# Final RMS norm of the second block: token sums on partitions, square root and reciprocal, and a broadcast back through the tensor engine

A Trainium2 kernel in raw Bass, reviewed for correctness before it was run.

## The reference

~~~python
import jax, jax.numpy as jnp
from jax import lax
import numpy as np
D_MODEL = 2048
BATCH = 1
SEQ = 256
DEPTH = 1
PLE_DIM = 256
MIX_WIDTH = D_MODEL
HG_KEY = 128
HG_VAL = 128
HG_WIDTH = MIX_WIDTH // 2
HG_HEADS = HG_WIDTH // HG_KEY
ATT_HEAD_DIM = 128
ATT_WIDTH = MIX_WIDTH - HG_WIDTH
ATT_HEADS = ATT_WIDTH // ATT_HEAD_DIM
DILATED_BRANCHES = ((128, 1), (512, 4), (2048, 16))
ATT_BLOCK = 128
CHUNK = 64
D_FF = 5632
CONV_WIDTH = 3
EPS = 1e-6
IN_SIZES = (HG_WIDTH, HG_WIDTH, HG_WIDTH, HG_WIDTH, ATT_WIDTH, ATT_WIDTH, ATT_WIDTH)
IN_COLS = sum(IN_SIZES)
def rms_norm(x, w):
    x32 = x.astype(jnp.float32)
    y = x32 * lax.rsqrt(jnp.mean(x32 * x32, axis=-1, keepdims=True) + EPS)
    return (y * w.astype(jnp.float32)).astype(x.dtype)
def hgrn2_mixer(q_raw, f_raw, i_raw, g_raw, lb, norm_w):
    B, S, _ = q_raw.shape
    f32 = jnp.float32
    q = jax.nn.silu(q_raw.astype(f32)).reshape(B, S, HG_HEADS, HG_KEY)
    lbh = lb.astype(f32).reshape(HG_HEADS, HG_KEY)
    f = lbh + (1.0 - lbh) * jax.nn.sigmoid(f_raw.astype(f32).reshape(B, S, HG_HEADS, HG_KEY))
    k = 1.0 - f
    logf = jnp.log(f)
    v = i_raw.astype(f32).reshape(B, S, HG_HEADS, HG_VAL)
    n_chunks = S // CHUNK
    def to_chunks(t):
        return t.reshape(B, n_chunks, CHUNK, HG_HEADS, t.shape[-1]).transpose(1, 0, 3, 2, 4)
    qc, kc, vc = to_chunks(q), to_chunks(k), to_chunks(v)
    bc = jnp.cumsum(to_chunks(logf), axis=3)
    causal = jnp.tril(jnp.ones((CHUNK, CHUNK), dtype=bool))
    def step(state, xs):
        qt, kt, vt, bt = xs
        inter = jnp.einsum('bhck,bhkv->bhcv', qt * jnp.exp(bt), state)
        rel = bt[:, :, :, None, :] - bt[:, :, None, :, :]
        decay = jnp.exp(jnp.where(causal[:, :, None], rel, -jnp.inf))
        scores = jnp.einsum('bhtk,bhsk,bhtsk->bhts', qt, kt, decay)
        intra = jnp.einsum('bhts,bhsv->bhtv', scores, vt)
        b_last = bt[:, :, -1, :]
        new_state = jnp.exp(b_last)[..., None] * state + jnp.einsum(
            'bhsk,bhsv->bhkv', kt * jnp.exp(b_last[:, :, None, :] - bt), vt)
        return new_state, inter + intra
    s0 = jnp.zeros((B, HG_HEADS, HG_KEY, HG_VAL), f32)
    _, oc = lax.scan(step, s0, (qc, kc, vc, bc))
    o = oc.transpose(1, 0, 3, 2, 4).reshape(B, S, HG_HEADS, HG_VAL)
    o = o * lax.rsqrt(jnp.mean(o * o, axis=-1, keepdims=True) + EPS)
    o = o.reshape(B, S, HG_WIDTH) * norm_w.astype(f32) * jax.nn.silu(g_raw.astype(f32))
    return o.astype(q_raw.dtype)
def dilated_branch(q, k, v, window, dilation):
    B, Sp, H, E = q.shape
    span = window // dilation
    nb = Sp // dilation // ATT_BLOCK
    def to_blocks(t):
        return t.reshape(B, nb, ATT_BLOCK, dilation, H, E).transpose(0, 3, 4, 1, 2, 5)
    def with_prev(t):
        prev = jnp.pad(t[:, :, :, :-1], ((0, 0), (0, 0), (0, 0), (1, 0), (0, 0), (0, 0)))
        return jnp.concatenate([prev, t], axis=4)
    qb = to_blocks(q)
    kw, vw = with_prev(to_blocks(k)), with_prev(to_blocks(v))
    s = jnp.einsum('brhnqe,brhnke->brhnqk', qb, kw) * (E ** -0.5)
    qi = jnp.arange(ATT_BLOCK)[:, None]
    kj = jnp.arange(2 * ATT_BLOCK)[None, :]
    dist = ATT_BLOCK + qi - kj
    blk = jnp.arange(nb)[:, None, None]
    valid = (dist >= 0) & (dist <= span) & ((blk > 0) | (kj >= ATT_BLOCK)[None])
    s = jnp.where(valid, s, -jnp.inf)
    lse = jax.nn.logsumexp(s, axis=-1)
    o = jnp.einsum('brhnqk,brhnke->brhnqe', jnp.exp(s - lse[..., None]), vw)
    o = o.transpose(0, 3, 4, 1, 2, 5).reshape(B, Sp, H, E)
    lse = lse.transpose(0, 3, 4, 1, 2).reshape(B, Sp, H)
    return o, lse
def dilated_attention_mixer(q_raw, k_raw, v_raw):
    B, S, _ = q_raw.shape
    unit = ATT_BLOCK * max(d for _, d in DILATED_BRANCHES)
    Sp = -(-S // unit) * unit
    def prep(t):
        t = t.astype(jnp.float32).reshape(B, S, ATT_HEADS, ATT_HEAD_DIM)
        return jnp.pad(t, ((0, 0), (0, Sp - S), (0, 0), (0, 0)))
    q, k, v = prep(q_raw), prep(k_raw), prep(v_raw)
    branches = [dilated_branch(q, k, v, w, d) for w, d in DILATED_BRANCHES]
    outs = jnp.stack([o for o, _ in branches])
    lses = jnp.stack([l for _, l in branches])
    wts = jax.nn.softmax(lses, axis=0)
    o = jnp.einsum('nbsh,nbshe->bshe', wts, outs)[:, :S]
    return o.reshape(B, S, ATT_WIDTH).astype(q_raw.dtype)
def conv_gated_mlp(u, w_up, conv_w, conv_b, w_down):
    S = u.shape[1]
    up = u @ w_up
    pad = jnp.pad(up, ((0, 0), (CONV_WIDTH - 1, 0), (0, 0)))
    up = conv_b + sum(pad[:, j:j + S] * conv_w[j] for j in range(CONV_WIDTH))
    gate, val = jnp.split(up, 2, axis=-1)
    return (jax.nn.gelu(gate, approximate=True) * val) @ w_down
def first_inputs(seed: int = 0) -> dict:
    key = jax.random.key(seed)
    ks = jax.random.split(key, 20)
    f32 = jnp.float32
    def nrm(k, shape, scale):
        return jax.random.normal(k, shape, f32) * scale
    def gain(k, shape):
        return 1.0 + 0.05 * jax.random.normal(k, shape, f32)
    L = DEPTH
    return {
        'x': nrm(ks[0], (BATCH, SEQ, D_MODEL), 1.0),
        'p': nrm(ks[1], (DEPTH, BATCH, SEQ, PLE_DIM), 1.0),
        'ln_mix_pre': gain(ks[2], (L, D_MODEL)),
        'w_in': nrm(ks[3], (L, D_MODEL, IN_COLS), D_MODEL ** -0.5),
        'lb_logits': nrm(ks[4], (L, HG_WIDTH), 0.1),
        'hgrn_norm': gain(ks[5], (L, HG_WIDTH)),
        'w_out': nrm(ks[6], (L, MIX_WIDTH, D_MODEL), MIX_WIDTH ** -0.5),
        'ln_mix_post': gain(ks[7], (L, D_MODEL)),
        'ln_ffn_pre': gain(ks[8], (L, D_MODEL)),
        'w_up': nrm(ks[9], (L, D_MODEL, 2 * D_FF), D_MODEL ** -0.5),
        'conv_w': nrm(ks[10], (L, CONV_WIDTH, 2 * D_FF), CONV_WIDTH ** -0.5),
        'conv_b': nrm(ks[11], (L, 2 * D_FF), 0.02),
        'w_down': nrm(ks[12], (L, D_FF, D_MODEL), D_FF ** -0.5),
        'ln_ffn_post': gain(ks[13], (L, D_MODEL)),
        'w_pe': nrm(ks[14], (L, PLE_DIM, D_MODEL), PLE_DIM ** -0.5),
        'w_pg': nrm(ks[15], (L, D_MODEL, D_MODEL), D_MODEL ** -0.5),
    }
def first_block(x, p, ln_mix_pre, w_in, lb_logits, hgrn_norm, w_out, ln_mix_post,
              ln_ffn_pre, w_up, conv_w, conv_b, w_down, ln_ffn_post, w_pe, w_pg):
    lb_all = jnp.cumsum(jax.nn.softmax(lb_logits.astype(jnp.float32), axis=0), axis=0)
    lb_all = lb_all - lb_all[0]
    split_at = [int(c) for c in np.cumsum(IN_SIZES)[:-1]]
    h = x
    for l in range(DEPTH):
        u = rms_norm(h, ln_mix_pre[l])
        hq, hf, hi, hg, aq, ak, av = jnp.split(u @ w_in[l], split_at, axis=-1)
        o_rec = hgrn2_mixer(hq, hf, hi, hg, lb_all[l], hgrn_norm[l])
        o_att = dilated_attention_mixer(aq, ak, av)
        mixed = jnp.concatenate([o_rec, o_att], axis=-1) @ w_out[l]
        h = h + rms_norm(mixed, ln_mix_post[l])
        y = conv_gated_mlp(rms_norm(h, ln_ffn_pre[l]), w_up[l], conv_w[l], conv_b[l], w_down[l])
        h = h + rms_norm(y, ln_ffn_post[l])
        h = h + (p[l] @ w_pe[l]) * jax.nn.sigmoid(h @ w_pg[l])
    return h
MEM_LEN = 256
HEAD_DIM = 128
N_CONV_GROUPS = 4
CONV_W = N_CONV_GROUPS * HEAD_DIM
CONV_K = 31
N_FOX_HEADS = 8
FOX_W = N_FOX_HEADS * HEAD_DIM
N_MEM_HEADS = 4
MEM_W = N_MEM_HEADS * HEAD_DIM
MIX_W = CONV_W + FOX_W + MEM_W
Q_BLOCK = 128
FORGET_BIAS_INIT = 2.0
SPLITS = (
    CONV_W,
    2 * CONV_W,
    3 * CONV_W,
    3 * CONV_W + FOX_W,
    3 * CONV_W + 2 * FOX_W,
    3 * CONV_W + 3 * FOX_W,
    3 * CONV_W + 3 * FOX_W + N_FOX_HEADS,
    3 * CONV_W + 4 * FOX_W + N_FOX_HEADS,
    3 * CONV_W + 4 * FOX_W + N_FOX_HEADS + MEM_W,
)
D_IN = 3 * CONV_W + 4 * FOX_W + N_FOX_HEADS + 2 * MEM_W
def rmsnorm(x, g):
    xf = x.astype(jnp.float32)
    y = xf * lax.rsqrt(jnp.mean(xf * xf, axis=-1, keepdims=True) + EPS)
    return (y * g.astype(jnp.float32)).astype(x.dtype)
def layernorm(x, g, b):
    xf = x.astype(jnp.float32)
    mu = jnp.mean(xf, axis=-1, keepdims=True)
    var = jnp.mean(jnp.square(xf - mu), axis=-1, keepdims=True)
    y = (xf - mu) * lax.rsqrt(var + EPS)
    return (y * g.astype(jnp.float32) + b.astype(jnp.float32)).astype(x.dtype)
def causal_depthwise_conv(u, w, b):
    y = lax.conv_general_dilated(
        u, w[:, None, :], window_strides=(1,), padding=[(CONV_K - 1, 0)],
        dimension_numbers=('NWC', 'WIO', 'NWC'), feature_group_count=u.shape[-1])
    return y + b
def fox_attention(q, k, v, logf):
    B, S, H, Dh = q.shape
    nb = S // Q_BLOCK
    cT = jnp.cumsum(logf, axis=1).transpose(0, 2, 1)
    qb = q.reshape(B, nb, Q_BLOCK, H, Dh).transpose(1, 0, 2, 3, 4)
    cb = cT.reshape(B, H, nb, Q_BLOCK).transpose(2, 0, 1, 3)
    k_pos = jnp.arange(S)
    scale = Dh ** -0.5
    def block(args):
        i, qi, ci = args
        s = jnp.einsum('bqhd,bkhd->bhqk', qi, k).astype(jnp.float32) * scale
        bias = ci[..., :, None] - cT[..., None, :]
        q_pos = i * Q_BLOCK + jnp.arange(Q_BLOCK)
        mask = k_pos[None, :] <= q_pos[:, None]
        s = jnp.where(mask, s + bias, -jnp.inf)
        p = jax.nn.softmax(s, axis=-1).astype(v.dtype)
        return jnp.einsum('bhqk,bkhd->bqhd', p, v)
    out = lax.map(block, (jnp.arange(nb), qb, cb))
    return out.transpose(1, 0, 2, 3, 4).reshape(B, S, H * Dh)
def memory_attention(q, mk, mv):
    B, S, H, Dh = q.shape
    s = jnp.einsum('bshd,bmhd->bhsm', q, mk).astype(jnp.float32) * (Dh ** -0.5)
    p = jax.nn.softmax(s, axis=-1).astype(mv.dtype)
    return jnp.einsum('bhsm,bmhd->bshd', p, mv).reshape(B, S, H * Dh)
def second_inputs(seed: int = 0) -> dict:
    key = jax.random.key(seed)
    ks = jax.random.split(key, 16)
    n = jax.random.normal
    f32 = jnp.float32
    return {
        "x": n(ks[0], (BATCH, SEQ, D_MODEL), f32),
        "mem": n(ks[1], (BATCH, MEM_LEN, D_MODEL), f32),
        "norm_g": 1.0 + 0.05 * n(ks[2], (DEPTH, D_MODEL), f32),
        "mem_norm_g": 1.0 + 0.05 * n(ks[3], (DEPTH, D_MODEL), f32),
        "w_in": n(ks[4], (DEPTH, D_MODEL, D_IN), f32) * D_MODEL ** -0.5,
        "b_f": FORGET_BIAS_INIT + 0.1 * n(ks[5], (DEPTH, N_FOX_HEADS), f32),
        "conv_w": n(ks[6], (DEPTH, CONV_K, CONV_W), f32) * CONV_K ** -0.5,
        "conv_b": 0.02 * n(ks[7], (DEPTH, CONV_W), f32),
        "conv_ln_g": 1.0 + 0.05 * n(ks[8], (DEPTH, CONV_W), f32),
        "conv_ln_b": 0.02 * n(ks[9], (DEPTH, CONV_W), f32),
        "w_conv_pw": n(ks[10], (DEPTH, CONV_W, CONV_W), f32) * CONV_W ** -0.5,
        "w_mem_kv": n(ks[11], (DEPTH, D_MODEL, 2 * MEM_W), f32) * D_MODEL ** -0.5,
        "w_out": n(ks[12], (DEPTH, MIX_W, D_MODEL), f32) * MIX_W ** -0.5,
        "final_g": 1.0 + 0.05 * n(ks[13], (D_MODEL,), f32),
    }
def second_block(x, mem, norm_g, mem_norm_g, w_in, b_f, conv_w, conv_b, conv_ln_g,
              conv_ln_b, w_conv_pw, w_mem_kv, w_out, final_g):
    B, S, _ = x.shape
    for l in range(DEPTH):
        h = rmsnorm(x, norm_g[l])
        proj = h @ w_in[l]
        (cv_a, cv_b, cv_gate, fq, fk, fv, f_logit, fox_gate,
         mq, mem_gate) = jnp.split(proj, SPLITS, axis=-1)
        u = cv_a * jax.nn.sigmoid(cv_b)
        u = causal_depthwise_conv(u, conv_w[l], conv_b[l])
        u = jax.nn.silu(layernorm(u, conv_ln_g[l], conv_ln_b[l]))
        y_conv = (u @ w_conv_pw[l]) * jax.nn.silu(cv_gate)
        logf = jax.nn.log_sigmoid(f_logit.astype(jnp.float32) + b_f[l].astype(jnp.float32))
        shp = (B, S, N_FOX_HEADS, HEAD_DIM)
        y_fox = fox_attention(fq.reshape(shp), fk.reshape(shp), fv.reshape(shp), logf)
        y_fox = y_fox * jax.nn.silu(fox_gate)
        mkv = rmsnorm(mem, mem_norm_g[l]) @ w_mem_kv[l]
        mk, mv = jnp.split(mkv, 2, axis=-1)
        mshp = (B, mem.shape[1], N_MEM_HEADS, HEAD_DIM)
        y_mem = memory_attention(mq.reshape(B, S, N_MEM_HEADS, HEAD_DIM),
                                 mk.reshape(mshp), mv.reshape(mshp))
        y_mem = y_mem * jax.nn.silu(mem_gate)
        y = jnp.concatenate([y_conv, y_fox, y_mem], axis=-1)
        x = x + y @ w_out[l]
    return rmsnorm(x, final_g)
def setup_inputs(seed=0):
    out = dict(first_inputs(seed))
    for name, value in second_inputs(seed + 1).items():
        if name != "x":
            out[name + "_2"] = value
    return out
def reference(
    x, p, ln_mix_pre, w_in, lb_logits, hgrn_norm, w_out, ln_mix_post, ln_ffn_pre, w_up, conv_w,
    conv_b, w_down, ln_ffn_post, w_pe, w_pg, mem_2, norm_g_2, mem_norm_g_2, w_in_2, b_f_2,
    conv_w_2, conv_b_2, conv_ln_g_2, conv_ln_b_2, w_conv_pw_2, w_mem_kv_2, w_out_2, final_g_2,
):
    x = first_block(
        x, p, ln_mix_pre, w_in, lb_logits, hgrn_norm, w_out, ln_mix_post, ln_ffn_pre, w_up,
        conv_w, conv_b, w_down, ln_ffn_post, w_pe, w_pg,
    )
    return second_block(
        x, mem_2, norm_g_2, mem_norm_g_2, w_in_2, b_f_2, conv_w_2, conv_b_2, conv_ln_g_2,
        conv_ln_b_2, w_conv_pw_2, w_mem_kv_2, w_out_2, final_g_2,
    )
_drawn_inputs = setup_inputs
def setup_inputs(seed=0):
    import zlib
    import numpy as np
    out = dict(_drawn_inputs(seed))
    spreads = {}
    factors = {'conv_b': 3.489,
     'mem_2': 3.391,
     'norm_g_2': 4.972,
     'mem_norm_g_2': 8.0,
     'b_f_2': 64.0,
     'conv_b_2': 39.043,
     'conv_ln_g_2': 42.152,
     'conv_ln_b_2': 171.871,
     'w_mem_kv_2': 3.228}
    for name, (base, spread) in spreads.items():
        noise = np.random.default_rng([zlib.crc32(name.encode()), seed]).standard_normal(out[name].shape)
        drawn = base * np.exp(spread * noise) if base else spread * noise
        out[name] = __import__('jax').numpy.asarray(drawn.astype(out[name].dtype))
    for name, factor in factors.items():
        out[name] = (out[name] * factor).astype(out[name].dtype)
    return out
~~~

## The kernel before

This version passed the check below.

Parts that the change does not touch are left out, as marked.

~~~python
from contextlib import ExitStack
import numpy as np
import concourse.bass as bass
from concourse import mybir
F32 = mybir.dt.float32
F32R = mybir.dt.float32r
BF16 = mybir.dt.bfloat16
U8 = mybir.dt.uint8
ALU = mybir.AluOpType
ACT = mybir.ActivationFunctionType
AX_X = mybir.AxisListType.X
P = 128
T = 256
D = 2048
KT = D // P
HEADS = 8
MEM_HEADS = 4
GROUPS = 4
TAPS = 31
FF = 5632
FT = FF // P
DOWN_CELLS = 11
BW = KT * P
NS = 4
EPS = 1e-6
SCALE = float(P) ** -0.5
LEVELS = 8
PARTS = 3
FOX_ROWS = 2 * PARTS * HEADS
QUARTERS = 4
WARM = 11
MASKED = -1e30
G_MIX, U_MIX = 0, 0
G_OUT, U_OUT = 60, 60
G_FILL, U_FILL = 76, 76
G_UP, U_UP = 80, 80
G_DOWN, U_DOWN = 168, 168
G_PE = 232
G_AHEAD = 238
G_PG, U_PG = 234, 184
G_CONV, U_CONV = 250, 200
G_FOX, U_FOX = 258, 208
G_MEM, U_MEM = 290, 240
G_CG, U_CG = 298, 248
G_PW = 302
G_OUT2, U_OUT2 = 303, 252
N_BLOCKS = 319
V = {}
# ... lines 49 to 57 left out
N_VEC = _vector_columns()
# ... lines 59 to 71 left out
def build(nc, a, out):
    with ExitStack() as ctx:
        def sem(name):
            return ctx.enter_context(nc.semaphore(name))
# ... lines 76 to 116 left out
        KB = 1024
# ... lines 118 to 215 left out
        out_parts = (slice(0, 2), slice(2, 4), slice(4, 8), slice(8, 12), slice(12, 14), slice(14, 16))
        h4 = over("h4", a_at, 0, [P, KT, T])
        o_out = over("o_out", a_at, 16 * KB, [P, KT, T])
        assert at[0] <= nc.sbuf_top, at[0] - nc.sbuf_top
        ps = ctx.enter_context(nc.psum_tensor("ps", [P, 2, 2 * T], F32))
        ps_lev = ctx.enter_context(nc.psum_tensor("ps_lev", [P, 2, 2, T], F32))
        ps_sc = ctx.enter_context(nc.psum_tensor("ps_sc", [P, 2 * T], F32))
        ps_t = ctx.enter_context(nc.psum_tensor("ps_t", [P, 2 * T], F32))
        bank_a = ctx.enter_context(nc.psum_tensor("bank_a", [P, 2 * T], F32))
        ps_a, ps_cross = bank_a[:, 0:T], bank_a[:, T:T + P]
        bank_b = ctx.enter_context(nc.psum_tensor("bank_b", [P, 2 * T], F32))
        ps_b = bank_b[:, 0:T]
        wide_banks = [ps_lev[:, b, :, :].rearrange("p a b -> p (a b)") for b in range(2)]
        first_outputs = [ps_lev[:, 0, 0, :], ps_lev[:, 1, 0, :], ps_b]
        gate_banks = [wide_banks[1], ps[:, 0, :], ps[:, 1, :], wide_banks[1]]
        out_banks = [ps[:, 0, :], ps[:, 1, :], wide_banks[0], ps[:, 1, :]]
        whole_outputs = [ps_lev[:, 0, 0, :], ps_lev[:, 1, 0, :], ps_sc[:, 0:T], ps_t[:, 0:T]]
        pair_banks = [*wide_banks, ps_sc[:, :], ps_t[:, :], bank_b[:, :], ps[:, 0, :], ps[:, 1, :]]
        S = {}
        def s(name):
            if name not in S:
                S[name] = sem(name)
            return S[name]
        once = {name: (kind, n + 1) for kind, names in (
            ("summed", ("x_summed", "mixed_summed", "h1_summed", "mem_summed", "y_summed", "h3_summed", "uc_summed",
                        "usq_summed", "h4_summed")),
            ("mean_square", ("uc_ms",)),
            ("normed", ("x_norm", "mixed_norm", "h1_norm", "mem_norm", "y_norm", "h3_norm", "uc_norm", "h4_norm")),
            ("squares_added", ("mem_sum", "uc_sum", "usq_sum")),
            ("vector_made", ("x_halved", "h1_halved", "wfg_ready", "z_abs", "usq_ready", "cs_ready")),
            ("scalar_made", ("wfg_split", "z_exp", "z_ln", "cl_sig", "h4_last_sq")),
        ) for n, name in enumerate(names)}
        def event(name):
            kind, n = once[name]
            return s(kind), n
        steps = {name: (kind, n * count) for kind, count, names in (
            ("square_added", KT, ("mixed_acc", "y_acc", "h3_acc", "h4_acc")),
            ("gain_put", KT, ("mixed_gain", "y_gain", "h4_gain")),
            ("residual_made", QUARTERS, ("h1_made", "h2_made")),
            ("tile_high", KT, ("xs_mem_hi", "xs_u_hi")),
            ("quarter_squared", QUARTERS, ("x_squared", "h1_sq")),
        ) for n, name in enumerate(names)}
        def step(name, n):
            kind, before = steps[name]
            return s(kind), n + before
        w_landed = [sem(f"w_landed{i}") for i in range(NS)]
        w_hi, w_lo, w_used = sem("w_hi"), sem("w_lo"), sem("w_used")
        part_made, small_ready, out_free = sem("part_made"), sem("small_ready"), sem("out_free")
        vector_step, scalar_step, pool_step = sem("vector_step"), sem("scalar_step"), sem("pool_step")
        def wait(eng, name, n):
            if not (isinstance(n, int) and n == 0):
                eng.wait_ge(s(name), n)
        def output_made(eng, g, o, last, before):
            eng.wait_ge(*((w_used, g + 1) if o == last else (part_made, before + o + 1)))
        block = ctx.enter_context(nc.Block())
        def cells_of(c):
            return slice(c * BW // QUARTERS, (c + 1) * BW // QUARTERS)
        def x_part(c):
            return slice(KT + c * KT * T // QUARTERS if c else 0, KT + (c + 1) * KT * T // QUARTERS)
        def x_pair(n):
            return slice(KT + 2 * n * T if n else 0, KT + 2 * (n + 1) * T)
        FIRST = 3
# ... lines 278 to 296 left out
        def _(sp):
# ... lines 298 to 353 left out
            for n, part in enumerate(out_parts):
                sp.wait_ge(s("o_ready"), n + 1)
                sp.dma_start(out[:, part, :], o_out[:, part, :]).then_inc(s("out_done"), 16)
            sp.wait_ge(s("out_done"), len(out_parts) * 16)
        @block.scalar
        def _(act):
            chain = Chain(act, scalar_step)
            link = chain.link
            def ahead_hi():
                act.wait_ge(w_landed[G_AHEAD % NS], 16 * (G_AHEAD // NS + 1))
                act.wait_ge(w_used, G_AHEAD - NS + 1)
                act.activation(whi[:, G_AHEAD % NS, :], ahead[:, :], ACT.Copy).then_inc(w_hi, 1)
            def hi(start, i, per, j, cells=KT):
                slot = (start + j) % NS
                act.wait_ge(w_landed[slot], i * (16 * per // NS) + 16 * ((start + j) // NS + 1))
                act.activation(whi[:, slot, 0:cells * P], stage[:, slot, 0:cells * P], ACT.Copy).then_inc(w_hi, 1)
            def evac(u, b, ahead=0, bank=None):
                act.wait_ge(w_used, u + ahead + 1)
                act.wait_ge(out_free, u + 1)
                act.activation(small[:, b, :], (ps[:, b, :] if bank is None else bank)[:, T:2 * T], ACT.Copy).then_inc(small_ready, 1)
            def inverse_root(t, waits, done):
                act.wait_ge(*waits)
                link(act.activation(t, t, ACT.Ln))
                act.activation(t, t, ACT.Exp, scale=-0.5).then_inc(done, 1)
            def ln_ahead():
                act.preload_act_table(ACT.Ln)
            def norm(t, name, sums):
                act.wait_ge(*event(name + "_summed"))
                link(act.activation(t, sums, ACT.Ln, scale=1.0 / D, bias=eps[:, 0:1]))
# ... lines 383 to 667 left out
            for n in range(GROUPS):
# ... lines 669 to 676 left out
                if n == GROUPS - 1:
                    act.wait_ge(*event("z_abs"))
                    act.activation(z1[:, :], z1[:, :], ACT.Exp, scale=-1.0).then_inc(event("z_exp")[0], 1)
                    act.wait_ge(*event("z_exp"))
                    act.activation(z1[:, :], z1[:, :], ACT.Ln, bias=1.0).then_inc(event("z_ln")[0], 1)
                act.wait_ge(s("cv_lin"), n + 1)
                act.activation(ce[:, :], cx[:, 1, :], ACT.Tanh, scale=0.5).then_inc(s("cv_sig"), 1)
                if n == 0:
                    hi(G_CONV, 0, 0, 4)
                    act.wait_ge(s("fox_in"), 3 * 16)
                    act.activation(wfg_hi, wfg[:, :, :], ACT.Copy).then_inc(event("wfg_split")[0], 1)
            def fox_turned(n):
                wait(act, "fp_turned", n + 1)
                act.activation(fpT[:, 0:3 * P], ps_t[:, 0:3 * P], ACT.Copy).then_inc(s("fpT_ready"), 1)
            def fox_out(n):
                wait(act, "fo_done", n + 1)
                act.activation(xs_y[:, bass.ds(GROUPS + n, 1), 0:T], fo[:, :].unsqueeze(1), ACT.Copy).then_inc(s("fo_hi"), 1)
            def tap_column(tap, k):
                return vec[:, bass.ds(V["taps"] + k * TAPS + tap, 1)]
            def first_taps():
                act.wait_ge(s("u_ready"), GROUPS)
                for k in range(GROUPS):
                    act.activation(uc[:, k, :], upad[:, k, 0:T], ACT.Identity, scale=tap_column(0, k),
                                   bias=column("conv_b_2", k)).then_inc(s("product_made"), 1)
            def tap_products(i, j):
                made = (sg_c, usq)[j % 2]
                if not (isinstance(i, int) and j <= 2):
                    act.wait_ge(s("product_added"), i * 8 + 2 * (j - 2))
                for k in range(GROUPS):
                    act.activation(made[:, k:k + 1, :], upad[:, k:k + 1, bass.ds(4 * i + j, T)], ACT.Copy,
                                   scale=tap_column(4 * i + j, k)).then_inc(s("product_made"), 1)
            def fox_head(i, before=None):
                u = U_FOX + 4 * i
# ... lines 710 to 732 left out
                wait(act, "fg_lin", i + 1)
                act.activation(fge[:, :], fgx[:, :], ACT.Tanh, scale=0.5).then_inc(s("fg_tanh"), 1)
                wait(act, "fv_turned", i + 1)
                act.activation(fvtok[:, :, :], ps_b.rearrange("p (a b) -> p a b", a=2), ACT.Copy).then_inc(s("fvtok_ready"), 1)
                wait(act, "fox_max", i + 1)
                act.activation(fs[:, 0:P], fs[:, 0:P], ACT.Exp, bias=cols[:, 10:11], accum_out=cols[:, 12:13]).then_inc(s("fox_exp"), 1)
                act.activation(fs[:, P:3 * P], fs[:, P:3 * P], ACT.Exp, bias=cols[:, 11:12], accum_out=cols[:, 13:14]).then_inc(s("fox_exp"), 1)
                if before is not None:
                    tap_products(before, 6)
# ... lines 742 to 744 left out
            def memory_turned(n):
                act.wait_ge(s("mp_turned"), n + 1)
                act.activation(fpT[:, :], ps_t[:, :], ACT.Copy).then_inc(s("mpT_ready"), 1)
            def memory_out(n):
                act.wait_ge(s("mo_done"), n + 1)
                act.activation(xs_y[:, GROUPS + HEADS + n, 0:T], fo[:, :], ACT.Copy).then_inc(s("mo_hi"), 1)
            for n in range(MEM_HEADS):
                u = U_MEM + 2 * n
# ... lines 753 to 756 left out
                    inverse_root(mu[:, :], event("uc_ms"), event("uc_norm")[0])
                evac(u + 1, 1, G_PG - U_PG)
                hi(G_MEM, 0, 0, 2 * n + 4)
                memory_out(n - 1) if n else fox_out(HEADS - 1)
                act.wait_ge(s("mem_max"), n + 1)
                for t in range(2):
                    act.activation(fs[:, t * T:t * T + T], ps_sc[:, t * T:t * T + T], ACT.Exp, bias=cols[:, 20 + t:21 + t],
                                   accum_out=cols[:, 22 + t:23 + t]).then_inc(s("mem_exp"), 1)
                act.wait_ge(s("mg_lin"), n + 1)
                act.activation(fge[:, :], fgx[:, :], ACT.Tanh, scale=0.5).then_inc(s("mg_tanh"), 1)
                act.wait_ge(s("mv_turned"), n + 1)
                act.activation(fvtok[:, :, :], ps_b.rearrange("p (a b) -> p a b", a=2), ACT.Copy).then_inc(s("mvtok_ready"), 1)
            act.wait_ge(s("cl_ready"), GROUPS)
            act.activation(usq[:, :, :], uc[:, :, :], ACT.Tanh, scale=0.5).then_inc(event("cl_sig")[0], 1)
            for k in range(GROUPS):
                evac(U_CG + k, k % 2, G_CG - U_CG)
                hi(G_CG, 0, 0, k + 3)
                if k == 1:
                    memory_turned(MEM_HEADS - 1)
                if k == 0:
                    act.wait_ge(*event("cs_ready"))
                    act.activation(xs_cv[:, :, 0:T], uc[:, :, :], ACT.Copy).then_inc(s("xs_cv_hi"), 1)
                if k == 2:
                    memory_out(MEM_HEADS - 1)
                act.wait_ge(s("cg_lin"), k + 1)
                act.activation(usq[:, k, :], sg_c[:, k, :], ACT.Tanh, scale=0.5).then_inc(s("cg_sig"), 1)
            for k in range(GROUPS):
                act.wait_ge(s("yc_ready"), k + 1)
                split_hi(xs_y[:, k, 0:T], usq[:, k, :], "xs_yc_hi")
            hi(G_PW, 0, 0, 3)
            ln_ahead()
            with act.Fori(0, 3) as i:
                for j in range(4):
                    evac(U_OUT2 + 4 * i + j, j % 2, G_OUT2 - U_OUT2)
                    hi(G_OUT2, i, 4, j + 3)
            for j in range(3):
                evac(U_OUT2 + 12 + j, j % 2, G_OUT2 - U_OUT2)
                if j < 1:
                    hi(G_OUT2, 0, 0, 12 + j + 3)
            act.wait_ge(w_used, N_BLOCKS)
            act.activation(sq4[:, 1, :], ps[:, 1, 0:T], ACT.Square).then_inc(event("h4_last_sq")[0], 1)
            norm(rstd[:, :], "h4", ps_a)
        @block.vector
        def _(dve):
            chain = Chain(dve, vector_step)
            link = chain.link
            def lo(start, i, per, j, cells=KT):
                dve.wait_ge(w_hi, i * per + (start + j + 1))
                slot = (start + j) % NS
                part = slice(0, cells * P)
                dve.tensor_tensor(wlo[:, slot, part], stage[:, slot, part], whi[:, slot, part].bitcast(F32),
                                  ALU.subtract).then_inc(w_lo, 1)
            def ahead_lo():
                dve.wait_ge(w_hi, G_AHEAD + 1)
                dve.tensor_tensor(wlo[:, G_AHEAD % NS, :], ahead[:, :], whi[:, G_AHEAD % NS, :].bitcast(F32),
                                  ALU.subtract).then_inc(w_lo, 1)
            def add(u, b, dst=None, bank=None):
                dve.wait_ge(small_ready, u + 1)
                dve.tensor_tensor(tmp[:, b, :] if dst is None else dst, (ps[:, b, :] if bank is None else bank)[:, 0:T], small[:, b, :],
                                  ALU.add).then_inc(out_free, 1)
            def scaled(u, b, dst, done, by=None, factor=None):
                dve.wait_ge(out_free, u + 3)
                by = rstd[:, :] if by is None else by
                if factor is None:
                    dve.tensor_tensor(dst, tmp[:, b, :], by, ALU.mult).then_inc(s(done), 1)
                else:
                    dve.scalar_tensor_tensor(out=dst, in0=tmp[:, b, :], scalar=factor, in1=by,
                                             op0=ALU.mult, op1=ALU.mult).then_inc(s(done), 1)
            def queries_scaled(u, b):
                dve.wait_ge(out_free, u + 3)
                for half, dst in ((slice(0, P), aqT[:, 0:P]), (slice(P, T), aqT[:, T - 1:P - 1:-1])):
                    dve.scalar_tensor_tensor(out=dst, in0=tmp[:, b, half], scalar=SCALE, in1=rstd[:, half],
# ... lines 829 to 835 left out
            def quarters_added(t, ready):
                for c in range(1, QUARTERS):
                    dve.wait_ge(*step(ready, c + 1))
                    link(dve.tensor_tensor(t[:, quarter(0), :], t[:, quarter(0), :], t[:, quarter(c), :], ALU.add))
            def quarter_halved(t, done):
                link(dve.tensor_tensor(t[:, 0:2, :], t[:, 0:2, :], t[:, 2:4, :], ALU.add))
                dve.tensor_tensor(acc[:, :], t[:, 0, :], t[:, 1, :], ALU.add).then_inc(event(done)[0], 1)
            def split_x(c):
                dve.wait_ge(s("xg"), (c + 1) * KT // QUARTERS)
# ... lines 845 to 871 left out
            def mem_lo(tiles):
                for k in tiles:
                    dve.wait_ge(*step("xs_mem_hi", k + 1))
                    dve.scalar_tensor_tensor(out=xs_mem[:, k, T:2 * T], in0=mem_raw[:, k, :],
                                             scalar=column("mem_norm_g_2", k), in1=xs_mem[:, k, 0:T].bitcast(F32),
# ... lines 877 to 881 left out
            def recurrence_variance(n):
                wait(dve, "o_summed", n + 1)
                dve.tensor_scalar(var[:, :], ps_a, 1.0 / P, EPS, ALU.mult, ALU.add).then_inc(s("var_ready"), 1)
            def recurrence_gated(n):
                recurrence_gain(n)
# ... lines 887 to 1294 left out
            def fox_head(i, before=None):
# ... lines 1296 to 1317 left out
                link(dve.tensor_reduce(cols[:, 9:10], fs[:, P:3 * P], AX_X, ALU.max))
                dve.tensor_scalar(cols[:, 10:12], cols[:, 8:10], -1.0, None, ALU.mult).then_inc(s("fox_max"), 1)
                lo(G_FOX, i, 4, 6)
                wait(dve, "fox_exp", 2 * i + 2)
                link(dve.reciprocal(cols[:, 14:16], cols[:, 12:14]))
                dve.tensor_scalar(fs[:, 0:P], fs[:, 0:P], cols[:, 14:15], None, ALU.mult).then_inc(s("fp_ready"), 1)
                dve.tensor_scalar(fs[:, P:3 * P], fs[:, P:3 * P], cols[:, 15:16], None, ALU.mult).then_inc(s("fp_ready"), 1)
                if before is not None:
                    fox_split(before)
# ... lines 1327 to 1344 left out
            for n in range(MEM_HEADS):
# ... lines 1346 to 1355 left out
                link(dve.tensor_reduce(cols[:, 18:20], ps_sc[:, :].rearrange("p (c t) -> p c t", c=2), AX_X, ALU.max))
                dve.tensor_scalar(cols[:, 20:22], cols[:, 18:20], -1.0, None, ALU.mult).then_inc(s("mem_max"), 1)
                scaled(u + 1, 1, fgx[:, :], "mg_lin")
                lo(G_MEM, 0, 0, 2 * n + 4)
# ... lines 1360 to 1373 left out
            for k in range(GROUPS):
                dve.tensor_scalar(uc[:, k, :], uc[:, k, :], column("conv_ln_g", k), column("conv_ln_b", k),
                                  ALU.mult, ALU.add).then_inc(s("cl_ready"), 1)
            dve.wait_ge(*event("cl_sig"))
            dve.scalar_tensor_tensor(out=uc[:, :, :], in0=usq[:, :, :], scalar=1.0, in1=uc[:, :, :],
                                     op0=ALU.add, op1=ALU.mult).then_inc(event("cs_ready")[0], 1)
# ... lines 1380 to 1388 left out
                                      ALU.subtract).then_inc(s("xs_cv"), 1)
                if k == 2:
                    memory_split(MEM_HEADS - 1)
                dve.wait_ge(s("cg_sig"), k + 1)
                link(dve.scalar_tensor_tensor(out=sg_c[:, k, :], in0=usq[:, k, :], scalar=1.0, in1=sg_c[:, k, :],
                                              op0=ALU.add, op1=ALU.mult))
            for k in range(GROUPS + 1):
                if k < GROUPS:
                    output_made(dve, G_PW, k, GROUPS - 1, 14)
                    dve.scalar_tensor_tensor(out=usq[:, k, :], in0=whole_outputs[k], scalar=0.25, in1=sg_c[:, k, :],
                                             op0=ALU.mult, op1=ALU.mult).then_inc(s("yc_ready"), 1)
                if k:
                    dve.wait_ge(s("xs_yc_hi"), k)
                    dve.tensor_tensor(xs_y[:, k - 1, T:2 * T], usq[:, k - 1, :], xs_y[:, k - 1, 0:T].bitcast(F32),
                                      ALU.subtract).then_inc(s("xs_yc"), 1)
            lo(G_PW, 0, 0, 3)
            def out2(i, j, ahead):
                u = U_OUT2 + 4 * i + j
                add(u, j % 2)
                if ahead:
                    lo(G_OUT2, i, 4, j + 3)
                dve.wait_ge(out_free, u + 3)
                k = 4 * i + j
                dve.tensor_tensor(h4[:, bass.ds(k, 1), :], tmp[:, j % 2:j % 2 + 1, :], h[:, bass.ds(k, 1), :],
                                  ALU.add).then_inc(s("h4_ready"), 1)
            with dve.Fori(0, 3) as i:
                for j in range(4):
                    out2(i, j, True)
            for j in range(3):
                out2(3, j, j < 1)
            dve.wait_ge(*event("h4_norm"))
            dve.wait_ge(*step("h4_gain", KT - 1))
            for part in out_parts[:-1]:
                by = rstd[:, :].unsqueeze(1).to_broadcast([P, part.stop - part.start, T])
                dve.tensor_tensor(o_out[:, part, :], h4[:, part, :], by, ALU.mult).then_inc(s("o_ready"), 1)
            link(dve.tensor_tensor(o_out[:, KT - 2, :], h4[:, KT - 2, :], rstd[:, :], ALU.mult))
            dve.scalar_tensor_tensor(out=o_out[:, KT - 1, :], in0=ps[:, 1, 0:T], scalar=column("final_g", KT - 1),
                                     in1=rstd[:, :], op0=ALU.mult, op1=ALU.mult).then_inc(s("o_ready"), 1)
        @block.gpsimd
        def _(pool):
            chain = Chain(pool, pool_step)
            link = chain.link
            def decays(i):
                wait(pool, "fk_ready", i + 1)
                wait(pool, "q_ready", i + 1)
                wait(pool, "lev_ready", i * 5)
                for L in range(LEVELS):
                    m = 2 ** L
                    keys, queries = lev_in[:, L, 0:P], lev_in[:, L, P:T]
                    if L < LEVELS - 1:
                        k0, s0, q1, p1 = key_half(kk[:, :], m), key_half(sfx[:, :], m), query_half(qq[:, :], m), query_half(pfx[:, :], m)
                        keys, queries = by_tile(keys, 0, m, m), queries.rearrange("p (c b m) -> p c b m", c=2, m=m)
                        first_total, second_total = by_tile(pfx[:, :], m - 1, P + 1, m, 0), by_tile(pfx[:, :], 2 * m - 1, P + 1 - 2 * m, m, 0)
                    else:
                        k0, s0, q1, p1 = kk[:, 0:P], sfx[:, 0:P], qq[:, P:T], pfx[:, P:T]
                    link(pool.tensor_tensor(queries, q1, p1, ALU.mult))
                    if L == 0:
                        both = ones[:, :].unsqueeze(1).to_broadcast([P, 2, P])
                        link(pool.tensor_tensor(sfx[:, :].rearrange("p (a b) -> p a b", a=2), both, both, ALU.mult))
                    pool.tensor_tensor(keys, k0, s0, ALU.mult).then_inc(s("lev_in_ready"), 1)
                    if L < LEVELS - 1:
                        pool.wait_ge(s("lev_in_ready"), i * LEVELS + L + 1)
                        link(pool.tensor_tensor(s0, s0, second_total, ALU.mult))
                        link(pool.tensor_tensor(p1, p1, first_total, ALU.mult))
            decays(0)
            with pool.Fori(0, HEADS - 1) as n:
# ... lines 1455 to 1457 left out
            def squares_and_gain(count, tile, sq, ready, done, gain):
                link(pool.memset(acc[:, :], 0.0))
                total = acc[:, :].unsqueeze(1)
                with pool.Fori(0, count) as i:
                    chain.enter(i, 1)
                    ready(i)
                    link(pool.tensor_tensor(sq, tile(i), tile(i), ALU.mult))
                    pool.tensor_tensor(total, total, sq, ALU.add).then_inc(step(done + "_acc", 0)[0], 1)
                    if gain is not None:
                        g = column(gain, i).unsqueeze(2).to_broadcast([P, 1, T])
                        pool.tensor_tensor(tile(i), tile(i), g, ALU.mult).then_inc(step(done + "_gain", 0)[0], 1)
                    pool.wait_ge(*step(done + "_acc", i + 1))
                    chain.leave(count)
            squares_and_gain(KT, lambda i: mixed[:, bass.ds(i, 1), :], sq1[:, :].unsqueeze(1),
                             lambda i: pool.wait_ge(out_free, U_OUT + i + 3), "mixed", "ln_mix_post")
            pool.wait_ge(*event("h1_norm"))
            def token_norm(i, first=False):
                for q in range(4):
# ... lines 1476 to 1478 left out
                    src = first_up[:, q, :] if first and q < 2 else tmp[:, q % 2, :]
                    pool.tensor_tensor(upb[:, q % 2, 2:T + 2], src, rstd[:, :], ALU.mult).then_inc(s("up_ready"), 1)
            def memory_square(k):
                tile = mem_again[:, bass.ds(k, 1), :]
# ... lines 1483 to 1497 left out
            for k in range(HEADS):
                pool.tensor_tensor(mkv[:, k, :], mkv[:, k, :], acc[:, :], ALU.mult).then_inc(s("mkv_ready"), 1)
            pool.wait_ge(s("mkv_ready"), HEADS)
            squares_and_gain(KT - 1, lambda i: y[:, bass.ds(i, 1), :], sq2[:, :].unsqueeze(1),
                             lambda i: pool.wait_ge(out_free, U_DOWN + i + 3), "y", "ln_ffn_post")
            pool.wait_ge(*step("y_acc", KT))
            pool.tensor_tensor(y[:, KT - 1, :], y[:, KT - 1, :], column("ln_ffn_post", KT - 1).to_broadcast([P, T]),
                               ALU.mult).then_inc(step("y_gain", 0)[0], 1)
            pool.wait_ge(*event("y_norm"))
            squares_and_gain(KT, lambda i: h[:, bass.ds(i, 1), :], sq3.unsqueeze(1),
                             lambda i: pool.wait_ge(s("h3_ready"), i + 1), "h3", None)
            def add_tap(i, j):
                made = (sg_c, usq)[j % 2]
# ... lines 1511 to 1528 left out
            squares_and_gain(KT - 1, lambda i: h4[:, bass.ds(i, 1), :], sq4[:, 0:1, :],
                             lambda i: pool.wait_ge(s("h4_ready"), i + 1), "h4", "final_g")
        @block.tensor
        def _(pe):
            def product(slot, c, act, bank, start, stop):
                dst = ps[:, bank, :] if isinstance(bank, int) else bank
                pe.matmul(dst, whi[:, slot, c * P:(c + 1) * P], act, start=start, stop=False)
                return pe.matmul(dst[:, T:2 * T], wlo[:, slot, c * P:(c + 1) * P], act[:, 0:T],
                                 start=False, stop=stop)
            def cells(slot, bank, xs, order, opens=True, closes=True, ready=None):
                for n, c in enumerate(order):
                    if ready is not None:
# ... lines 1541 to 1546 left out
            def whole(start, i, per, j, u, bank, xs, order=tuple(range(KT)), ready=None):
                await_block(start, i, per, j, u)
                cells((start + j) % NS, bank, xs, order, ready=ready).then_inc(w_used, 1)
            def column_sums(dst, srcs, waits, done):
                for n, src in enumerate(srcs):
                    pe.wait_ge(*waits(n))
                    ins = pe.matmul(dst, ones[:, :], src, start=n == 0, stop=n == len(srcs) - 1)
                ins.then_inc(event(done)[0], 1)
            def turn(dst, src, done, inc=1):
                ins = pe.transpose(dst, src, ident[:, :])
                if inc:
# ... lines 1558 to 1824 left out
            for j in range(2):
                await_block(G_CONV, 0, 0, j, U_CONV + j)
                cells((G_CONV + j) % NS, j, act_a, range(late), closes=False,
                      ready=None if j else lambda c: pe.wait_ge(s("xs_n"), c + 1))
            for j in range(2):
                cells((G_CONV + j) % NS, j, act_a, range(late, KT), opens=False,
                      ready=None if j else lambda c: pe.wait_ge(s("xs_n"), c + 1)).then_inc(w_used, 1)
            column_sums(ps_b, [acc[:, :]], lambda n: step("h3_acc", KT), "h3_summed")
            for j in range(2, 2 * GROUPS):
# ... lines 1834 to 1839 left out
                if j == 2 * GROUPS - 2:
                    pe.wait_ge(s("fl_added"), 1)
                    pe.matmul(ps_t[0:FOX_ROWS, 0:T], both_rows[:, :], fs[0:2 * FOX_ROWS, 0:T], start=True, stop=True).then_inc(s("fl_ready"), 1)
            def fox_turned(n):
                wait(pe, "fp_ready", 2 * n + 2)
                for c in range(3):
                    turn(ps_t[:, c * P:(c + 1) * P], fs[:, c * P:(c + 1) * P], "fp_turned", c == 2)
            def fox_out(n):
                wait(pe, "fvtok_ready", n + 1)
                wait(pe, "fpT_ready", n + 1)
                weighted(ps_a, fvtok, fpT).then_inc(s("fo_ready"), 1)
            def fox_head(i, before=None):
                u = U_FOX + 4 * i
# ... lines 1853 to 1878 left out
            def memory_out(n):
# ... lines 1880 to 1882 left out
                pe.matmul(ps_a, fvtok[:, 0, :], fpT[:, 0:T], start=True, stop=False)
                pe.matmul(ps_a, fvtok[:, 1, :], fpT[:, T:2 * T], start=False, stop=True).then_inc(s("mo_ready"), 1)
            pe.wait_ge(s("mkv_ready"), HEADS)
            for n in range(MEM_HEADS):
# ... lines 1887 to 1904 left out
                    column_sums(ps_lev[:, 0, 0, :], [sg_c[:, 2, :]], lambda n: event("uc_sum"), "uc_summed")
                if n == 2:
                    column_sums(ps_lev[:, 1, 0, :], [usq[:, 0, :]], lambda n: event("usq_sum"), "usq_summed")
            for k in range(GROUPS):
                whole(G_CG, 0, 0, k, U_CG + k, k % 2, act_a)
                if k == 1:
                    memory_turned(MEM_HEADS - 1)
                if k == 2:
                    memory_out(MEM_HEADS - 1)
            pe.wait_ge(s("xs_cv"), 1)
            parts(G_PW, range(GROUPS), GROUPS - 1, GROUPS, xs_cv)
            pe.wait_ge(s("fo_split"), HEADS)
            pe.wait_ge(s("mo_split"), MEM_HEADS)
            order = tuple(range(GROUPS, KT)) + tuple(range(GROUPS))
            with pe.Fori(0, 3) as i:
                for j in range(4):
                    whole(G_OUT2, i, 4, j, U_OUT2 + 4 * i + j, j % 2, xs_y, order,
                          ready=None if j else lambda c: c == 0 and pe.wait_ge(s("xs_yc"), GROUPS))
            for j in range(3):
                whole(G_OUT2, 3, 4, j, U_OUT2 + 12 + j, j % 2, xs_y, order)
            await_block(G_OUT2, 3, 4, 3, U_OUT2 + 15)
            slot = (G_OUT2 + 3) % NS
            last_out = ps[:, 1, 0:T]
            pe.matmul(last_out, ident[:, :], h[:, KT - 1, :], start=True, stop=False)
            for c in order:
                cell = slice(c * P, (c + 1) * P)
                pe.matmul(last_out, whi[:, slot, cell], xs_y[:, c, 0:T], start=False, stop=False)
                pe.matmul(last_out, whi[:, slot, cell], xs_y[:, c, T:2 * T], start=False, stop=False)
                ins = pe.matmul(last_out, wlo[:, slot, cell], xs_y[:, c, 0:T], start=False, stop=c == order[-1])
            ins.then_inc(w_used, 1)
            column_sums(ps_a, [acc[:, :], sq4[:, 1, :]],
                        lambda n: event("h4_last_sq") if n else step("h4_acc", KT - 1), "h4_summed")
def kernel(**inputs):
    import concourse.bacc as bacc
    from concourse.bass_utils import run_bass_kernel_spmd
    f32, b16 = np.float32, mybir.dt.np(BF16)
    get = {n: np.asarray(x) for n, x in inputs.items()}
    def features(x):
        return np.ascontiguousarray(x.T.reshape(-1, P, x.shape[0]).transpose(1, 0, 2))
    def vector(x):
        return x.reshape(-1, P).T
    def blocks(w):
        k, n = w.shape
        return w.reshape(k // P, P, n // P, P).transpose(2, 1, 0, 3).reshape(n // P, P, k)
    w_in, w_in2 = get["w_in"][0], get["w_in_2"][0]
    hq, hf, hi, hg, aq, ak, av = (blocks(w) for w in np.split(w_in, 7, axis=1))
    mkv = blocks(get["w_mem_kv_2"][0])
    mix = np.stack([hf, hq, hi, aq, ak, av, hg, mkv], axis=1).reshape(8 * HEADS, P, BW)
    mix = np.delete(mix, [7, 15, 8 * HEADS - 9, 8 * HEADS - 1], axis=0)
    up = blocks(get["w_up"][0])
    up = np.stack([up[:FT], up[FT:]], axis=1).reshape(2 * FT, P, BW)
    w_a = np.concatenate([mix, blocks(get["w_out"][0]), mkv[[0, 1, HEADS - 2, HEADS - 1]], up])
    w_down = get["w_down"][0].reshape(4, DOWN_CELLS, P, KT, P).transpose(3, 0, 2, 1, 4).reshape(4 * KT, P, DOWN_CELLS * P)
    w_pe = blocks(get["w_pe"][0]).reshape(2, 8, P, 2, P).transpose(0, 2, 1, 3, 4).reshape(2, P, BW)
    c = GROUPS * P
    fw = HEADS * P
    at = np.cumsum([0, c, c, c, fw, fw, fw, HEADS, fw, c, c])
    cv_a, cv_b, cv_g, fq, fk, fv, fl, fg, mq, mg = (w_in2[:, a:b] for a, b in zip(at[:-1], at[1:]))
    conv = np.stack([blocks(cv_a), blocks(cv_b)], axis=1).reshape(2 * GROUPS, P, BW)
    fox = np.stack([blocks(fq), blocks(fk), blocks(fv), blocks(fg)], axis=1).reshape(4 * HEADS, P, BW)
    mem = np.stack([blocks(mq), blocks(mg)], axis=1).reshape(2 * MEM_HEADS, P, BW)
    pw = blocks(get["w_conv_pw_2"][0]).transpose(1, 0, 2).reshape(1, P, BW)
    w_b = np.concatenate([w_pe, blocks(get["w_pg"][0]), conv, fox, mem, blocks(cv_g), pw, blocks(get["w_out_2"][0])])
    wfg = np.ascontiguousarray(np.tile(fl.reshape(KT, P, HEADS).transpose(1, 0, 2), 2 * PARTS))
    bfox = np.tile(get["b_f_2"].reshape(HEADS), 2 * PARTS).reshape(FOX_ROWS, 1)
# ... lines 1970 to 2006 left out
    for name, x in arrays.items():
        sent[f"in_{name}"] = np.ascontiguousarray(x)
        drams[name] = nc.dram_tensor(f"in_{name}", x.shape, mybir.dt.from_np(x.dtype), kind="ExternalInput").ap()
    out = nc.dram_tensor("out", (P, KT, T), F32, kind="ExternalOutput").ap()
# ... lines 2011 to 2015 left out
~~~

## The change

The tail of the kernel computes one inverse root per token. Instead of broadcasting the sums to a full [P, T] tile and running Ln and Exp over it, the new code puts the 256 token sums on partitions as a [P, 2] column pair, so the Sqrt and the reciprocal touch two elements per partition. Two diagonal tiles and one matmul with `ones` then spread the result over all partitions in `bank_b`. The vector engine scales the output straight from PSUM, while the scalar engine makes an SBUF copy in `rstd` for the last tile, whose other input is already in PSUM.

~~~diff
--- before.py
+++ after.py
@@ -242,9 +242,9 @@
             ("mean_square", ("uc_ms",)),
             ("normed", ("x_norm", "mixed_norm", "h1_norm", "mem_norm", "y_norm", "h3_norm", "uc_norm", "h4_norm")),
             ("squares_added", ("mem_sum", "uc_sum", "usq_sum")),
             ("vector_made", ("x_halved", "h1_halved", "wfg_ready", "z_abs", "usq_ready", "cs_ready")),
-            ("scalar_made", ("wfg_split", "z_exp", "z_ln", "cl_sig", "h4_last_sq")),
+            ("scalar_made", ("wfg_split", "z_exp", "z_ln", "cl_sig", "h4_last_sq", "h4_root", "h4_copied")),
         ) for n, name in enumerate(names)}
         def event(name):
             kind, n = once[name]
             return s(kind), n
@@ -783,9 +783,9 @@
             for k in range(GROUPS):
                 act.wait_ge(s("yc_ready"), k + 1)
                 split_hi(xs_y[:, k, 0:T], usq[:, k, :], "xs_yc_hi")
             hi(G_PW, 0, 0, 3)
-            ln_ahead()
+            act.preload_act_table(ACT.Sqrt)
             with act.Fori(0, 3) as i:
                 for j in range(4):
                     evac(U_OUT2 + 4 * i + j, j % 2, G_OUT2 - U_OUT2)
                     hi(G_OUT2, i, 4, j + 3)
@@ -794,9 +794,12 @@
                 if j < 1:
                     hi(G_OUT2, 0, 0, 12 + j + 3)
             act.wait_ge(w_used, N_BLOCKS)
             act.activation(sq4[:, 1, :], ps[:, 1, 0:T], ACT.Square).then_inc(event("h4_last_sq")[0], 1)
-            norm(rstd[:, :], "h4", ps_a)
+            act.wait_ge(*event("h4_summed"))
+            act.activation(cols[:, 4:6], ps_a[:, 0:2], ACT.Sqrt, scale=1.0 / D, bias=eps[:, 0:1]).then_inc(event("h4_root")[0], 1)
+            act.wait_ge(*event("h4_norm"))
+            act.activation(rstd[:, :], bank_b[:, 0:T], ACT.Copy).then_inc(event("h4_copied")[0], 1)
         @block.vector
         def _(dve):
             chain = Chain(dve, vector_step)
             link = chain.link
@@ -1415,14 +1418,20 @@
                 for j in range(4):
                     out2(i, j, True)
             for j in range(3):
                 out2(3, j, j < 1)
+            dve.wait_ge(*event("h4_root"))
+            link(dve.reciprocal(cols[:, 6:8], cols[:, 4:6]))
+            for t in range(2):
+                dve.tensor_scalar(fs[:, t * P:(t + 1) * P], ident[:, :], cols[:, 6 + t:7 + t], None, ALU.mult).then_inc(s("h4_diagonal"), 1)
+            dve.wait_ge(*step("h4_gain", KT - 1))
             dve.wait_ge(*event("h4_norm"))
-            dve.wait_ge(*step("h4_gain", KT - 1))
+            by_rows = bank_b[:, 0:T]
             for part in out_parts[:-1]:
-                by = rstd[:, :].unsqueeze(1).to_broadcast([P, part.stop - part.start, T])
+                by = by_rows.unsqueeze(1).to_broadcast([P, part.stop - part.start, T])
                 dve.tensor_tensor(o_out[:, part, :], h4[:, part, :], by, ALU.mult).then_inc(s("o_ready"), 1)
-            link(dve.tensor_tensor(o_out[:, KT - 2, :], h4[:, KT - 2, :], rstd[:, :], ALU.mult))
+            link(dve.tensor_tensor(o_out[:, KT - 2, :], h4[:, KT - 2, :], by_rows, ALU.mult))
+            dve.wait_ge(*event("h4_copied"))
             dve.scalar_tensor_tensor(out=o_out[:, KT - 1, :], in0=ps[:, 1, 0:T], scalar=column("final_g", KT - 1),
                                      in1=rstd[:, :], op0=ALU.mult, op1=ALU.mult).then_inc(s("o_ready"), 1)
         @block.gpsimd
         def _(pool):
@@ -1931,10 +1940,16 @@
                 pe.matmul(last_out, whi[:, slot, cell], xs_y[:, c, 0:T], start=False, stop=False)
                 pe.matmul(last_out, whi[:, slot, cell], xs_y[:, c, T:2 * T], start=False, stop=False)
                 ins = pe.matmul(last_out, wlo[:, slot, cell], xs_y[:, c, 0:T], start=False, stop=c == order[-1])
             ins.then_inc(w_used, 1)
-            column_sums(ps_a, [acc[:, :], sq4[:, 1, :]],
-                        lambda n: event("h4_last_sq") if n else step("h4_acc", KT - 1), "h4_summed")
+            pe.wait_ge(*step("h4_acc", KT - 1))
+            pe.wait_ge(*event("h4_last_sq"))
+            for t in range(2):
+                for n, src in enumerate((acc[:, :], sq4[:, 1, :])):
+                    ins = pe.matmul(ps_a[:, t:t + 1], src[:, t * P:(t + 1) * P], ones[:, 0:1], start=n == 0, stop=n == 1)
+            ins.then_inc(event("h4_summed")[0], 1)
+            pe.wait_ge(s("h4_diagonal"), 2)
+            pe.matmul(bank_b[:, 0:T], ones[:, :], fs[:, 0:T], start=True, stop=True).then_inc(event("h4_norm")[0], 1)
 def kernel(**inputs):
     import concourse.bacc as bacc
     from concourse.bass_utils import run_bass_kernel_spmd
     f32, b16 = np.float32, mybir.dt.np(BF16)
~~~

## The check

The check is the build for the chip, then a run in the instruction-level simulator with its race detector on. The run must end, and the outputs must be finite and agree with the reference within bounds. The ways it can end:

A. it passes
B. a data race: two accesses to the same memory (SBUF, PSUM or DRAM) that nothing orders, a PSUM bank conflict among them
C. a semaphore race: a wait that different increments can meet, or an increment or clear that is not ordered with a wait and can change what the wait sees
D. deadlock or hang: instructions wait on each other for ever, whether the build finds the cycle, the simulator stops, or the run times out
E. NaN or inf turns up in an output or on the way
F. wrong values: finite, but they differ from the reference by more than the check allows
G. a read of memory that was never written or still holds another tile's data, or an access out of bounds
H. the build refuses the kernel: no space, an operand or instruction that the hardware rules do not allow, or a check of the builder such as low-precision accumulation
I. the chip stops the program with an error

## The review, before the run

**`bank_b`, the riskiest buffer.** PE writes it with `pe.matmul(bank_b[:, 0:T], ones[:, :], fs[:, 0:T], ...)` and increments `h4_norm`. Two engines then wait on that same event.
- ACT runs `act.activation(rstd[:, :], bank_b[:, 0:T], ACT.Copy)`.
- DVE runs `dve.tensor_tensor(o_out[:, part, :], h4[:, part, :], by, ALU.mult)`, with `by` taken from `by_rows = bank_b[:, 0:T]`.

Nothing orders the ACT copy against the first DVE products. DVE's `wait_ge(*event("h4_copied"))` comes only after five parts and the `KT - 2` tile have been read from the bank.

Both engines cover all 128 partitions, so every quadrant is shared. The copy reads 256 columns and the first DVE part processes 512 elements per partition. Both start on one semaphore value, so they overlap in practice as well as in order.

The Trainium skill's PSUM page states that two different engines on one bank and quadrant collide even when both only read. The colliding readers may get wrong data. As plain memory, read against read is harmless, so the result rests on whether the detector follows the bank rule.

In the visible code, ACT and DVE take turns on a bank. `add` waits for `small_ready` after `evac`, and the memory Exp waits for `mem_max`. Here that turn-taking is missing. Moving the `h4_copied` wait ahead of the loop over parts would restore it.

**`bank_b`, earlier use.** The last visible reader is the `mvtok_ready` copy on ACT, far earlier in ACT's program than `h4_root`. PE waits for `h4_diagonal`, which follows `h4_root`. Safe.

**`ps_a`.** Each column is a closed group of two matmuls. The start for t=1 clears the bank's bits, but column 0 is finished and keeps its data. ACT waits for `h4_summed`, incremented on the fourth matmul. Safe.

**Semaphore counts.**
- `scalar_made`: `h4_last_sq` is 5, `h4_root` 6 and `h4_copied` 7, all incremented by ACT in that order.
- `normed`: the eighth increment moves from ACT to PE. It follows `h4_diagonal`, hence all seven ACT increments and the earlier waits.
- `h4_diagonal`: two DVE increments against one wait for 2.
- `summed`: still 9.
- `h4_acc` and `h4_gain` keep their KT - 1 counts.

**Deadlock.** The chain is Square, sums, Sqrt, reciprocal and diagonals, broadcast, then consumers. No engine waits on a later step of its own. Safe.

**`fs` and `cols`.** The last visible use of `fs` is memory attention, and PE has passed `mo_split` well before. Any overlay on a weight slot or `sq4` is also finished when `h4_root` fires. `link` orders the reciprocal before its use as a pointer scalar. Columns 4 to 7 lie clear of the visible fox and memory columns.

**Layout.** Token t·128+j sits on partition j, column t. The diagonal puts its value at row j, column t·128+j, and the sum over rows returns it to that token's column on every partition. Correct.

**Operands.** Visible uses of `fs`, `acc`, `usq`, `ident` and `ones` are consistent with float32. The [P, 1] moving operand is small but ordinary. The last `scalar_tensor_tensor` has only one PSUM input because it takes `rstd`, which is why the copy exists. The other products also have one.

**Numerics.** Sqrt of mean plus eps followed by a reciprocal is as accurate as the check should need. Zeros times a finite scalar add nothing to the broadcast. The table preload names the function that is used.

**Build.** One more semaphore is allocated. The total cannot be counted from the visible lines, so a small risk remains.

The place that deserves the least trust is the pair of unordered `bank_b` reads after `h4_norm`.

Chances: A 33%, B 55%, C 2%, D 1%, E 1%, F 3%, G 1%, H 3%, I 1%.
Forecast: B.

## The result

The version failed with a data race.

~~~text
PsumBankConflict: PSUM bank conflict (core 0): Activation READ(bank_b) and the earlier DVE READ(bank_b) both use PSUM bank 7, partitions 0-31, and nothing orders them: the earlier instruction is DVE instruction #1596 and engine Activation is only synchronized with DVE instructions through #1590. Two engines may not access one 2048-byte PSUM bank within the same 32-partition quadrant at the same time, reads included and whether or not their bytes overlap (here partitions 0-127 on DVE and 0-127 on Activation): the bank is one single-ported RAM per partition and the hardware does not arbitrate. On trn2 the NEFF runs to completion and NRT reports TRAINIUM_NC_ERROR_TYPE_PSUM_COLLISION (NRT_EXEC_COMPLETED_WITH_ERR, code 1004), a colliding read can return corrupted data and a colliding Activation or DVE write is mostly dropped; measured for every pairing of a PE write, an Activation read or write and a DVE read or write in one block, clean across quadrants and across banks. Order the two with a semaphore wait, or put them on different banks. (neuron-cc's scheduler fences such pairs, in a pass concourse does not run; Tile serializes the accesses to each PSUM bank.)
Prior Instruction I-4516 : DVE TensorTensor out=[dt.float32@o_out_146_set+3584:[[4096, 128], [1, 256]]] in=[dt.float32@h4_145_set+3584:[[4096, 128], [1, 256]], dt.float32@bank_b_set:[[512, 128], [1, 256]]] op=AluOpType.mult  update:S[vector_step]++1
Current Instruction I-2347 : ACT Activation wait:S[normed]>=8 out=[dt.float32@rstd_60_set:[[256, 128], [1, 256]]] in=[dt.float32@bank_b_set:[[512, 128], [1, 256]], 0, 1, 0] func=ActivationFunctionType.Copy  update:S[scalar_made]++1
~~~

## The repair

A later version passed the same check. Against the failing version:

~~~diff
--- before.py
+++ after.py
@@ -791,20 +791,20 @@
                     hi(G_OUT2, i, 4, j + 3)
             for j in range(3):
                 evac(U_OUT2 + 12 + j, j % 2, G_OUT2 - U_OUT2)
                 if j < 1:
                     hi(G_OUT2, 0, 0, 12 + j + 3)
             act.wait_ge(w_used, N_BLOCKS)
             act.activation(sq4[:, 1, :], ps[:, 1, 0:T], ACT.Square).then_inc(event("h4_last_sq")[0], 1)
             act.wait_ge(*event("h4_summed"))
             act.activation(cols[:, 4:6], ps_a[:, 0:2], ACT.Sqrt, scale=1.0 / D, bias=eps[:, 0:1]).then_inc(event("h4_root")[0], 1)
-            act.wait_ge(*event("h4_norm"))
-            act.activation(rstd[:, :], bank_b[:, 0:T], ACT.Copy).then_inc(event("h4_copied")[0], 1)
+            act.wait_ge(s("h4_again"), 1)
+            act.activation(rstd[:, :], ps_t[:, 0:T], ACT.Copy).then_inc(event("h4_copied")[0], 1)
         @block.vector
         def _(dve):
             chain = Chain(dve, vector_step)
             link = chain.link
             def lo(start, i, per, j, cells=KT):
                 dve.wait_ge(w_hi, i * per + (start + j + 1))
                 slot = (start + j) % NS
                 part = slice(0, cells * P)
                 dve.tensor_tensor(wlo[:, slot, part], stage[:, slot, part], whi[:, slot, part].bitcast(F32),
@@ -1943,18 +1943,19 @@
             ins.then_inc(w_used, 1)
             pe.wait_ge(*step("h4_acc", KT - 1))
             pe.wait_ge(*event("h4_last_sq"))
             for t in range(2):
                 for n, src in enumerate((acc[:, :], sq4[:, 1, :])):
                     ins = pe.matmul(ps_a[:, t:t + 1], src[:, t * P:(t + 1) * P], ones[:, 0:1], start=n == 0, stop=n == 1)
             ins.then_inc(event("h4_summed")[0], 1)
             pe.wait_ge(s("h4_diagonal"), 2)
             pe.matmul(bank_b[:, 0:T], ones[:, :], fs[:, 0:T], start=True, stop=True).then_inc(event("h4_norm")[0], 1)
+            pe.matmul(ps_t[:, 0:T], ones[:, :], fs[:, 0:T], start=True, stop=True).then_inc(s("h4_again"), 1)
 def kernel(**inputs):
     import concourse.bacc as bacc
     from concourse.bass_utils import run_bass_kernel_spmd
     f32, b16 = np.float32, mybir.dt.np(BF16)
     get = {n: np.asarray(x) for n, x in inputs.items()}
     def features(x):
         return np.ascontiguousarray(x.T.reshape(-1, P, x.shape[0]).transpose(1, 0, 2))
     def vector(x):
         return x.reshape(-1, P).T
~~~

## Which parts matter

Each of these was run through the same check:

- only the part of the repair at lines 800 to 801 (from `act.wait_ge(*event("h4_norm"))`) of the failing version: deadlocked ("DeadlockException: Deadlock detected! / simulate(): machine quiescent with 7 timeline(s) still parked — deadlock: /   core 0 I-2347: parked on SemWait { wait: SyncWait { sync_type: semaphore, id: 210, ant_name: Some("h4_again"), wait_mode: sem_ge_imm, wait_value: Some(1), wait_reg: None }, receive_overhead_ns: 8 }")
- only the part of the repair at lines 1952 to 1952 (from `def kernel(**inputs):`) of the failing version: failed with a data race, as before

## Why

**The fault.** In the version before, ACT wrote the inverse root to `rstd` in SBUF, and DVE read it from there. The change puts the broadcast in PSUM and lets two engines read it in place. PE's `pe.matmul(bank_b[:, 0:T], ones[:, :], fs[:, 0:T], start=True, stop=True).then_inc(event("h4_norm")[0], 1)` writes the first half of the bank, and its increment releases both readers:

- ACT: `act.wait_ge(*event("h4_norm"))`, then `act.activation(rstd[:, :], bank_b[:, 0:T], ACT.Copy)`.
- DVE: `dve.wait_ge(*event("h4_norm"))`, then five products over `out_parts[:-1]` and the `link` product for tile `KT - 2`, all with `by_rows = bank_b[:, 0:T]` as an input.

The event orders each reader after the matmul. It does not order the readers with each other. `dve.wait_ge(*event("h4_copied"))` stands after all six DVE reads, so it protects only the last product, which reads `rstd`. Nothing makes ACT wait for a DVE read either.

**The message.** The DVE output is at `o_out_146_set+3584`. Tile 14 starts at 14 × 256 = 3584, so this is the `KT - 2` product, and its `vector_step` update matches `link`. The ACT instruction waits on `normed` for 8, which is `h4_norm`, the eighth name in its group.

ACT is said to be synchronized with DVE through #1590. The reported read is #1596, six later, which fits the five parts and the `KT - 2` product. #1590 would then be the second diagonal, which ACT knows of through `h4_diagonal`, PE and `h4_norm`. That numbering is inferred. On this reading all six DVE reads are unordered with the copy, and the tool names one of them. Both sides cover partitions 0-127 of bank 7, and the rule counts reads.

**The repair.** It has two halves:

- PE repeats the broadcast into another bank: `pe.matmul(ps_t[:, 0:T], ...).then_inc(s("h4_again"), 1)`.
- ACT waits for `h4_again` and copies from `ps_t`.

DVE is then the only reader of `bank_b` at this point, and ACT the only reader of `ps_t`. The pair may still run at the same time, but on different banks. That is a cure, because the shared bank is gone. The earlier visible DVE read of `ps_t` as `whole_outputs[3]` comes before `xs_yc`, which PE has long passed.

**What the runs of parts decide.** Both halves are needed.

- With the PE half alone, ACT still reads `bank_b`, and the race remains.
- With the ACT half alone, the run deadlocks. ACT's wait for `h4_again` comes before its copy, and no instruction increments that semaphore. In code order DVE's wait for `h4_copied` comes after its six reads, and its increment belongs to the copy that ACT never reaches.

A smaller repair would move `dve.wait_ge(*event("h4_copied"))` ahead of the loop over parts. Every DVE read would then follow the ACT copy, at the cost of delaying the first product (not run).

**Not settled.** The message does not say how far the copy and the DVE reads overlap in time. The runs do not say whether any value came out wrong.

## On a chip

Yes, if the two reads overlap: the Trainium skill's PSUM page measured a ScalarE read against a VectorE read on one bank and quadrant, and the run ended with status 1004 and mostly wrong data for the colliding readers. Here that could damage `rstd` or the output products. No chip run of this kernel is shown, so how much the reads overlap in practice is open.

## The review in hindsight

The review was right, and it chose B. The deciding step was to list the readers of `bank_b` after `h4_norm` and to see that DVE's wait for `h4_copied` comes only after "five parts and the `KT - 2` tile have been read from the bank". The tool named that `KT - 2` read. The smaller remedy the review offered, moving the wait ahead of the loop, was not run; the later version used a second bank instead.

There is one small flaw. "Both start on one semaphore value, so they overlap in practice as well as in order" leaves out DVE's other wait, `dve.wait_ge(*step("h4_gain", KT - 1))`, which stands just before it. DVE may therefore start later than ACT, and overlap in time was not shown. The conclusion does not need it, since the missing order alone makes the race.

## What to carry to other kernels

When a change moves a shared value from SBUF to PSUM, list every engine that reads the bank and look for an order between the readers, not only between the writer and each reader. One event that releases two engines onto one bank and quadrant, with nothing else to order them, is a conflict even if both only read. Either let one reader wait for the other's last read to complete, or give each its own bank and check that bank's earlier readers and writers too. If the repair adds a semaphore, add its wait and its increment together: here the ACT half alone deadlocked, and the extra matmul alone left the race.
